# A change to a kernel

A Trainium2 kernel in raw Bass. Each change is traced through the code before it is run; then its result is given, and at the end why.

## The inputs

From the reference program:

~~~python
D_MODEL = 1024
BATCH = 1
SEQ = 256
DEPTH = 2
N_MIXERS = 2
N_RET = (DEPTH + 1) // 2
N_LRU = DEPTH // 2
RET_HEADS = D_MODEL // 256
RET_DK = 256
RET_DV = 2 * RET_DK
RET_QK_W = RET_HEADS * RET_DK
RET_V_W = RET_HEADS * RET_DV
RET_CHUNK = 128
ROPE_BASE = 10000.0
LRU_WIDTH = 1536
LRU_BLOCK = 256
LRU_BLOCKS = LRU_WIDTH // LRU_BLOCK
LRU_CONV = 4
LRU_C = 8.0
D_FF = ((8 * D_MODEL // 3 + 255) // 256) * 256
NORM_EPS = 1e-6
DEPTH_2 = 1
GRID_W = 64
CTX_LEN = 256
D_SSD = D_MODEL
SSD_HEADDIM = 64
SSD_HEADS = D_SSD // SSD_HEADDIM
SSD_GROUPS = 4
SSD_HEADS_PER_GROUP = SSD_HEADS // SSD_GROUPS
SSD_STATE = 128
CONV_W = 5
CHUNK = 128
CONV_DIM = D_SSD + 2 * SSD_GROUPS * SSD_STATE
D_FOURIER = D_MODEL // 2
FOURIER_GROUPS = 4
FOURIER_CH = D_FOURIER // FOURIER_GROUPS
D_MIX = D_SSD + D_FOURIER
D_PROJ = D_SSD + CONV_DIM + 2 * SSD_HEADS + D_FOURIER
N_EXPERT_GROUPS = 4
EXPERTS_PER_GROUP = 8
N_EXPERTS = N_EXPERT_GROUPS * EXPERTS_PER_GROUP
TOP_K_INNER = 2
def setup_inputs(seed=0):
    out = dict(first_inputs(seed))
    for name, value in second_inputs(seed + 1).items():
        if name != "x":
            out[name + "_2"] = value
    return out
def setup_inputs(seed=0):
    import zlib
    import numpy as np
    out = dict(_drawn_inputs(seed))
    spreads = {}
    factors = {'lru_gate_b': 14.461,
     'ctx_2': 4.232,
     'norm1_2': 2.885,
     'conv_b_2': 8.0,
     'd_skip_2': 200.0,
     'ssd_norm_2': 3.546,
     'b_rg_2': 21.957,
     'b_re_2': 18.345,
     'norm2_2': 3.251}
    for name, (base, spread) in spreads.items():
        noise = np.random.default_rng([zlib.crc32(name.encode()), seed]).standard_normal(out[name].shape)
        drawn = base * np.exp(spread * noise) if base else spread * noise
        out[name] = jnp.asarray(drawn.astype(out[name].dtype))
    for name, factor in factors.items():
        out[name] = (out[name] * factor).astype(out[name].dtype)
    return out
~~~

## The kernel

This version passes the check below. Parts that the changes do not touch are left out, as marked.

~~~python
from contextlib import ExitStack
import numpy as np
import concourse.bass as bass
from concourse import mybir
F32 = mybir.dt.float32
I32 = mybir.dt.int32
ALU = mybir.AluOpType
ACT = mybir.ActivationFunctionType
AX_X = mybir.AxisListType.X
P = 128
T = 256
D = 1024
KD = D // P
EPS = 1e-6
HEADS, DK, DV = 4, 256, 512
KV = HEADS * DV // P
LW = 1536
KL = LW // P
LCONV = 4
LPAD = LCONV - 1
FF = 2816
KF = FF // P
SH, SP_, SG_, SN = 16, 64, 4, 128
KX, KB = D // P, SG_ * SN // P
CONV = 5
CPAD = CONV // 2
ND = 2 * SH
FG = 4
NG, NJ, FE = 4, 8, 512
NE = NG * NJ
KE = FE // P
CAP = 64
UNIT = 4096
BPU = UNIT // P
RING = 6
ROT = 6
STAT, MODB = 6, 7
_VEC = [("norm_g", 8 * KD), ("lconv_w", LCONV * KL), ("lconv_b", KL), ("lgate_b", 2 * KL), ("a_param", KL),
# ... lines 39 to 45 left out
NVEC = _n
STREAM = [("mod", 0, 2), ("ret_q", 0, 2), ("ret_k", 0, 2), ("ret_g", 0, 4), ("ret_v", 0, 4), ("ret_out", 0, 4),
# ... lines 48 to 56 left out
DENSE = _n
EXPERT_UNITS = 3 * NE
BODY = 12
TILE, _seq = {}, []
def _tiles(name, n):
    _seq.extend((name, i) for i in range(n))
# ... lines 63 to 78 left out
TURN_LAG = 3
# ... lines 80 to 92 left out
def head_order():
    yield "cb", 0
    yield "row", 0
    yield "row", 1
    for h in range(SH):
        if h + 2 < SH:
            if (h + 2) % 4 == 0:
                yield "cb", (h + 2) // 4
            yield "row", h + 2
        yield "y", h
# ... lines 103 to 113 left out
def two_blocks(nc, a, out):
    ctx = ExitStack()
    with ctx:
        def sb(name, shape, dt=F32):
            return ctx.enter_context(nc.sbuf_tensor(name, shape, dt))
        def sem(name):
            return ctx.enter_context(nc.semaphore(name))
        ps = ctx.enter_context(nc.psum_tensor("ps", [P, 8, 512], F32))
        ring = [sb(f"ring{s}", [P, UNIT]) for s in range(RING)]
        X = sb("X", [P, KD, T])
        ones = sb("ones", [P, P])
        ident = sb("ident", [P, P])
        upper = sb("upper", [P, P])
        iota = sb("iota", [P, CAP])
        vec = sb("vec", [P, NVEC])
        cst = sb("cst", [P, 2560])
# ... lines 130 to 139 left out
        HM = sb("HM", [P, 2 * KD, T])
        SQ = sb("SQ", [P, KD, T])
        work = sb("work", [P, 13888])
        H, M = HM[:, 0:KD, :], HM[:, KD:2 * KD, :]
# ... lines 144 to 146 left out
        def cut(v, *dims):
            if len(dims) == 1:
                return v
            if len(dims) == 2:
                return v.rearrange("p (a b) -> p a b", b=dims[1])
            return v.rearrange("p (a b c) -> p a b c", b=dims[1], c=dims[2])
        def at(off, *dims, of=None):
            return cut((work if of is None else of)[:, off:off + int(np.prod(dims))], *dims)
        def col(name, i=0, n=1, rows=P):
            return vec[0:rows, VOFF[name][0] + i:VOFF[name][0] + i + n]
# ... lines 157 to 159 left out
        on = at(0, 4, 512, of=flat_sq)
# ... lines 161 to 171 left out
        def r_tiles(i, n=1):
            return M[:, i:i + n, :] if i < KD else lr_tail[:, i - KD:i - KD + n, :]
# ... lines 174 to 187 left out
        nega = at(448, 2, ND, of=small)
        xw = cut(flat_hm, 4, D)
        rmask, decm = at(0, 2, 2, 384, of=flat_hm), at(1536, 2, 2, 384, of=flat_hm)
        ce = at(3072, 2, 512, of=flat_hm)
        cbx = at(0, 2, 384)
        ccs = cst[:, 0:256]
        clx, slx = at(256, 2, T, of=flat_cst), at(768, 2, T, of=flat_cst)
        smask = at(1280, 2, 384, of=flat_cst)
        zz, spec = at(0, 2, 512, of=flat_hm), at(1024, 2, T, of=flat_hm)
        t_tok = cut(flat_hm[:, KD * T:2 * KD * T], 2, D)
        macc = SQ
        wroute = at(0, KD, NG + NE)
        logits = at(288, 2, NG + NE)
        posP, gateP = at(384, NE // 2, 4), at(448, NE // 2, 4)
        msk, gw, pos1 = at(512, 2, NE), at(576, 2, NE), at(640, 2, NE)
        rt = at(704, 24, 64)
        S2, SGb, SGt = at(2240, 2, T), at(2752, 2, T), at(3264, 2, T)
        xg = at(3776, KD, P)
        gs, hx = at(4800, 2, KE * CAP), at(5312, 2, KE * CAP)
        yp = at(5824, D)
        slot_full = [sem(f"slot_full{i}") for i in range(RING)]
        slot_used = [sem(f"slot_used{i}") for i in range(RING)]
        bank_full = [sem(f"bank_full{i}") for i in range(ROT)]
        bank_read = [sem(f"bank_read{i}") for i in range(ROT)]
        s = {n: sem(n) for n in (
            "ld_x", "ld_vec", "ld_glob", "ld_ret", "ld_ssd", "ld_ctx", "ld_wdt", "ld_wfour", "ld_route",
            "ones_set", "csil_ready", "sq_ready", "stats_full", "rstd_ready", "h_ready", "x_ready", "rope_done",
            "on_ready", "omv_ready", "ors_ready", "pads_zero", "uc_ready", "lsp_dve", "lsp_act", "a_ready",
            "th_ready", "lsq_arg", "lsq_ready", "go_ready", "mod_full", "mod_ready", "conv_ready", "wt_ready",
            "dt_dve", "dt_act", "dt_ready", "tok6_ready", "xw_ready", "ea_ready", "dec_ready",
            "m_ready", "even_head", "y_ready", "exp_arg", "exp_ready", "msk_ready", "route_ready", "moe_init",
            "eq_ready", "sel_ready", "gath_full", "xg_ready", "sc_full", "sc_free", "gu_full", "gs_ready",
            "hx_ready", "y_full", "yp_ready", "out_done", "dve_step", "act_step")}
        def bank(t):
            return ps[:, t % ROT, :]
        def await_room(pe, t):
            if t >= ROT:
                pe.wait_ge(bank_read[t % ROT], t // ROT)
        def await_full(eng, t):
            eng.wait_ge(bank_full[t % ROT], t // ROT + 1)
        def await_read(eng, t):
            eng.wait_ge(bank_read[t % ROT], t // ROT + 1)
        NORMS = [("h", 0), ("x", 0), ("h", 1), ("x", 1), ("h", 2), ("x", 2), ("h", 3), ("x", 3), ("h", 4), ("h", 5),
                 ("h", 6), ("h", 7), ("h", 8)]
        def await_norm(eng, n):
            kind, i = NORMS[n]
            eng.wait_ge(s["h_ready"] if kind == "h" else s["x_ready"], (KD if kind == "h" else 4) * (i + 1))
        block = ctx.enter_context(nc.Block())
        @block.sync
        def _(sp):
            sp.dma_start(vec[:, :], a["vec"]).then_inc(s["ld_vec"], 16)
            sp.dma_start(X[:, :, :], a["x"]).then_inc(s["ld_x"], 16)
            for u in range(DENSE):
                if u >= RING:
                    sp.wait_ge(slot_used[u % RING], u // RING)
                sp.dma_start(ring[u % RING][:, :], a["dense"][u]).then_inc(slot_full[u % RING], 16)
            def expert_round(r):
                with sp.Fori(0, EXPERT_UNITS // BODY) as b:
                    for j in range(BODY):
                        u = DENSE + j
                        sp.wait_ge(slot_used[u % RING], b * (BODY // RING) + r * (EXPERT_UNITS // RING) + u // RING)
                        sp.dma_start(ring[u % RING][:, :], a["experts"][bass.ds(b * BODY + j, 1)]
                                     .rearrange("u p n -> (u p) n")).then_inc(slot_full[u % RING], 16)
            expert_round(0)
            sp.wait_ge(s["route_ready"], 1)
            n_rounds = sp.value_load(rounds[0:1, 0:1], min_val=1, max_val=T // CAP)
            with sp.If(n_rounds > 1):
                with sp.Fori(1, n_rounds) as r:
                    expert_round(r)
            sp.wait_ge(s["h_ready"], KD * 9)
            sp.dma_start(out, H).then_inc(s["out_done"], 16)
            sp.wait_ge(s["out_done"], 16)
        @block.gpsimd
        def _(pool):
            pool.dma_start(cst[:, :], a["ret_cst"]).then_inc(s["ld_ret"], 16)
            pool.dma_start(iota[:, :], a["glob"][:, 0:CAP]).then_inc(s["ld_glob"], 16)
            pool.dma_start(ident[:, :], a["glob"][:, CAP:CAP + P]).then_inc(s["ld_glob"], 16)
            pool.dma_start(upper[:, :], a["glob"][:, CAP + P:CAP + 2 * P]).then_inc(s["ld_glob"], 16)
            pool.dma_start(wdt[:, :, :], a["wdt"]).then_inc(s["ld_wdt"], 16)
            await_read(pool, TILE["s3", 0])
            pool.dma_start(cst[:, 0:2048], a["ssd_cst"]).then_inc(s["ld_ssd"], 16)
            await_read(pool, TILE["ffn_out1", 3])
            pool.dma_start(ctxT, a["ctx"]).then_inc(s["ld_ctx"], 16)
            pool.wait_ge(s["tok6_ready"], 1)
            pool.dma_start(wfour, a["wfour"]).then_inc(s["ld_wfour"], 16)
            pool.wait_ge(s["y_ready"], KX)
            pool.dma_start(wroute, a["wroute"]).then_inc(s["ld_route"], 16)
        @block.tensor
        def _(pe):
            left = []
            def weights(name, i):
                u = UNIT_AT[name, i]
                pe.wait_ge(slot_full[u % RING], 16 * (u // RING + 1))
                if u:
                    left.append(slot_used[(u - 1) % RING])
                return ring[u % RING]
            def mm(o, l, r, start, stop, inc=None):
                i = pe.matmul(o, l, r, start=start, stop=stop)
                if left:
                    assert inc is None
                    i.then_inc(left.pop(), 1)
                elif inc is not None:
                    i.then_inc(inc, 1)
            def gemm(name, tile, mtiles, ktiles, src, ready=None, cols=T, per=2, first_block=0, first_tile=0):
                for m in range(mtiles):
                    t = TILE[tile, first_tile + m // per]
                    if m % per == 0:
                        await_room(pe, t)
                    for c in range(ktiles):
                        b = first_block + m * ktiles + c
                        if b % BPU == 0:
                            gemm.w = weights(name, b // BPU)
                        if m == 0 and ready is not None:
                            ready(c)
                        last = c == ktiles - 1 and (m % per == per - 1 or m == mtiles - 1)
                        mm(bank(t)[:, (m % per) * cols:(m % per + 1) * cols], gemm.w[:, (b % BPU) * P:(b % BPU + 1) * P],
                           src(c), c == 0, c == ktiles - 1, bank_full[t % ROT] if last else None)
            def modulation(i):
                w = weights("mod", i)
                if i == 0:
                    pe.wait_ge(s["csil_ready"], 1)
                for m in range(4):
                    for c in range(KD):
                        b = m * KD + c
                        mm(ps[:, MODB, (4 * i + m) * 2:(4 * i + m) * 2 + 2], w[:, b * P:(b + 1) * P], csil[:, c, :],
                           c == 0, c == KD - 1, s["mod_full"] if m == 3 and c == KD - 1 else None)
            def norm_sums(squares):
                for j in range(4):
                    squares(j)
                    for c in (2 * j, 2 * j + 1):
                        mm(ps[:, STAT, 0:T], ones[:, :], SQ[:, c, :], c == 0, c == KD - 1,
                           s["stats_full"] if c == KD - 1 else None)
            def squares_of_input(i):
                return lambda j: pe.wait_ge(s["sq_ready"], 4 * i + j + 1)
            def squares_of_tiles(name):
                return lambda j: await_read(pe, TILE[name, j])
            def h_tiles(i):
                return lambda c: pe.wait_ge(s["h_ready"], KD * i + c + 1)
            def turned(t, srcs, last=True):
                for n, src in enumerate(srcs):
                    i = pe.transpose(bank(t)[:, n * P:(n + 1) * P], src, ident[:, :])
                i.then_inc(bank_full[t % ROT], 1)
            modulation(0)
# ... lines 331 to 344 left out
            def scores(h):
                t = TILE[f"s{h}", 0]
                await_room(pe, t)
                pe.wait_ge(s["rope_done"], 4 + h + 1)
                for c in range(2):
                    mm(bank(t)[:, 0:T], k[:, 2 * h + c, 0:P], q[:, 2 * h + c, :], c == 0, c == 1)
                for c in range(2):
                    mm(bank(t)[:, T:T + P], k[:, 2 * h + c, P:T], q[:, 2 * h + c, P:T], c == 0, c == 1,
                       bank_full[t % ROT] if c == 1 else None)
            def values(h):
                await_read(pe, TILE[f"s{h}", 0])
                await_read(pe, TILE["v", 2 * h + 1])
                t0, t1 = TILE[f"o{h}", 0], TILE[f"o{h}", 1]
                await_room(pe, t0)
                mm(bank(t0), sT[:, h % 2, 0:P], v[:, 0, h * DV:(h + 1) * DV], True, True, bank_full[t0 % ROT])
                await_room(pe, t1)
                mm(bank(t1), sT[:, h % 2, P:T], v[:, 0, h * DV:(h + 1) * DV], True, False)
                mm(bank(t1), sT[:, h % 2, T:T + P], v[:, 1, h * DV:(h + 1) * DV], False, True, bank_full[t1 % ROT])
            def turn_head(h):
                for tau in range(2):
                    t = TILE[f"t{h}", tau]
                    await_room(pe, t)
                    await_read(pe, TILE[f"o{h}", tau])
                    turned(t, [on[:, (2 * h + tau) % 4, c * P:(c + 1) * P] for c in range(4)])
# ... lines 369 to 380 left out
            def ffn(layer, i):
                gemm(f"ffn_in{layer}", f"ffn_in{layer}", 2 * KF, KD, lambda c: H[:, c, :], h_tiles(i))
                gemm(f"ffn_out{layer}", f"ffn_out{layer}", KD, KF, lambda c: hidden[:, c, :],
                     lambda c: await_read(pe, TILE[f"ffn_in{layer}", c // 2 * 2 + 1]))
# ... lines 385 to 416 left out
            def turn(m):
                pe.wait_ge(s["wt_ready"], m + 1)
                t = TILE["turn", m]
                await_room(pe, t)
                blocks = [wctx[:, m % 2, 0:P], wctx[:, m % 2, P:T]]
                if m < KX:
                    blocks += [xs_lat[:, m, 0:P], xs_lat[:, m, P:T]]
                turned(t, blocks)
# ... lines 425 to 463 left out
            for kind, i in head_order():
# ... lines 465 to 470 left out
                elif kind == "row":
                    t = TILE["row", i]
                    await_room(pe, t)
                    for d in range(2):
                        n = d * SH + i
                        mm(bank(t)[:, d * T:(d + 1) * T], ident[0:ND, n:n + 1].to_broadcast([ND, P]), a_lat[:, :], True,
                           True, bank_full[t % ROT] if d == 1 else None)
                else:
# ... lines 479 to 488 left out
                    state_of = h0[:, i // 4, :]
                    lo = (i % 4) * SP_
                    mm(bank(t)[rows, 0:T], xh[0], dm[:, 0, 0:T], True, False)
                    mm(bank(t)[rows, 0:P], xh[0], dm[:, 0, T:T + P], False, False)
                    mm(bank(t)[rows, P:T], xh[1], dm[:, 1, 0:P], False, False)
                    mm(bank(t)[rows, 0:T], xh[1], dm[:, 1, P:P + T], False, False)
                    mm(bank(t)[rows, 0:T], state_of[:, lo:lo + SP_], ce[:, par, 0:T], False, False)
                    mm(bank(t)[rows, 0:T], state_of[:, 256 + lo:256 + lo + SP_], ce[:, par, T:2 * T], False, True,
                       bank_full[t % ROT] if i % 2 == 1 else s["even_head"])
            def fourier(g):
# ... lines 499 to 508 left out
                for n, (tau, part, tab) in enumerate(((0, 0, clx), (1, 0, clx), (0, 1, slx), (1, 1, slx))):
                    lo = tau * 256 + part * P
                    mm(bank(t + 1)[:, 0:T], zz[:, g % 2, lo:lo + P], tab[:, tau, :], n == 0, n == 3,
                       bank_full[(t + 1) % ROT] if n == 3 else None)
                await_room(pe, t + 2)
# ... lines 514 to 525 left out
            for tau in range(2):
                for half in range(2):
                    tt = TILE["t_tok", 2 * tau + half]
                    await_room(pe, tt)
                    turned(tt, [H[:, 4 * half + c, tau * P:(tau + 1) * P] for c in range(4)])
            await_room(pe, t)
            for tau in range(2):
                for c in range(KD):
                    mm(bank(t)[:, tau * 64:tau * 64 + NG + NE], H[:, c, tau * P:(tau + 1) * P], wroute[:, c, :],
                       c == 0, c == KD - 1, bank_full[t % ROT] if tau == 1 and c == KD - 1 else None)
            t = TILE["route", 1]
            await_room(pe, t)
            pe.wait_ge(s["msk_ready"], 1)
            mm(bank(t)[:, 0:NE], upper[:, :], msk[:, 0, :], True, True)
            mm(bank(t)[:, NE:2 * NE], ones[:, :], msk[:, 0, :], True, False)
            mm(bank(t)[:, NE:2 * NE], upper[:, :], msk[:, 1, :], False, True)
            mm(bank(t)[:, 2 * NE:3 * NE], ones[:, :], msk[:, 0, :], True, False)
            mm(bank(t)[:, 2 * NE:3 * NE], ones[:, :], msk[:, 1, :], False, True, bank_full[t % ROT])
            for j in range(4):
                await_read(pe, TILE["t_tok", j])
            pe.wait_ge(s["route_ready"], 1)
            pe.wait_ge(s["moe_init"], 1)
            n_rounds = pe.value_load(rounds[0:1, 0:1], min_val=1, max_val=T // CAP)
            def scatter(use0, n0, par):
                for part in range(4):
                    pe.wait_ge(s["sc_free"], use0 + (n0 + part + 1))
                    for m in range(2):
                        c = 2 * part + m
                        i = pe.matmul(ps[:, 6 + (n0 + part) % 2, m * T:(m + 1) * T], yp[:, c * P:(c + 1) * P],
                                      SGt[:, par, :], start=True, stop=True)
                    i.then_inc(s["sc_full"], 1)
            with pe.Fori(0, n_rounds) as r:
                with pe.Fori(0, EXPERT_UNITS // BODY) as b:
                    turns = r * (EXPERT_UNITS // BODY) + b
                    for par in range(2):
                        pair = turns * 2 + par
                        def expert_weights(j):
                            u = DENSE + 6 * par + j
                            pe.wait_ge(slot_full[u % RING], turns * (16 * BODY // RING) + 16 * (u // RING + 1))
                            left.append(slot_used[(u - 1) % RING])
                            return ring[u % RING]
                        pe.wait_ge(s["sel_ready"], pair + 1)
                        for c in range(KD):
                            for tau in range(2):
                                i = pe.matmul(ps[:, 2 + c // 4, (c % 4) * P:(c % 4 + 1) * P],
                                              t_tok[:, tau, c * P:(c + 1) * P], S2[:, par, tau * P:(tau + 1) * P],
                                              start=tau == 0, stop=tau == 1)
                        i.then_inc(s["gath_full"], 1)
                        pe.wait_ge(s["sc_free"], turns * 10 + (5 * par + 1))
                        for tau in range(2):
                            i = pe.transpose(ps[:, 6 + 5 * par % 2, tau * P:(tau + 1) * P],
                                             SGb[:, par, tau * P:(tau + 1) * P], ident[:, :])
                        i.then_inc(s["sc_full"], 1)
                        pe.wait_ge(s["yp_ready"], pair + 1)
                        scatter(turns * 10, 5 * par + 1, 1 - par)
                        pe.wait_ge(s["xg_ready"], pair * 2 + 2)
                        for e in range(2):
                            for up in range(2):
                                w = expert_weights(2 * e + up)
                                for m in range(KE):
                                    for c in range(KD):
                                        bk = m * KD + c
                                        mm(ps[:, e, (up * KE + m) * CAP:(up * KE + m + 1) * CAP],
                                           w[:, bk * P:(bk + 1) * P], xg[:, c, e * CAP:(e + 1) * CAP], c == 0,
                                           c == KD - 1, s["gu_full"] if up == 1 and m == KE - 1 and c == KD - 1 else None)
                        for e in range(2):
                            pe.wait_ge(s["hx_ready"], pair * 2 + (e + 1))
                            w = expert_weights(4 + e)
                            for c in range(KE):
                                for half in range(2):
                                    mm(ps[e * CAP:(e + 1) * CAP, 4 + half, :], hx[:, e, c * CAP:(c + 1) * CAP],
                                       w[:, c * D + half * 512:c * D + (half + 1) * 512], c == 0, c == KE - 1,
                                       s["y_full"] if e == 1 and c == KE - 1 and half == 1 else None)
            pe.wait_ge(s["yp_ready"], n_rounds * (NE // 2) + 1)
            scatter(n_rounds * (5 * NE // 2), 0, 1)
            norm_sums(squares_of_input(8))
        @block.scalar
        def _(act):
            steps = [0]
            def fn(o, i, f, inc=None, **kw):
                x = act.activation(o, i, f, **kw)
                if inc is not None:
                    x.then_inc(inc, 1)
                return x
            def settle(x):
                x.then_inc(s["act_step"], 1)
                steps[0] += 1
                act.wait_ge(s["act_step"], steps[0])
            def read(t, o, f=ACT.Copy, cols=512, **kw):
                await_full(act, t)
                fn(o, bank(t)[:, 0:cols], f, bank_read[t % ROT], **kw)
            def pairs(v, j):
                return v[:, 2 * j:2 * j + 2, :].rearrange("p a b -> p (a b)")
            def squares(src, ready):
                for j in range(4):
                    ready(j)
                    fn(pairs(SQ, j), pairs(src, j), ACT.Square, s["sq_ready"])
            def inv_rms(n):
                act.wait_ge(s["stats_full"], n + 1)
                if n:
                    await_norm(act, n - 1)
                settle(fn(lnb[:, :], ps[:, STAT, 0:T], ACT.Ln, scale=1.0 / D, bias=col("eps")))
                fn(rstd[:, :], lnb[:, :], ACT.Exp, s["rstd_ready"], scale=-0.5)
            def mixer_out(name):
                for j in range(4):
                    t = TILE[name, j]
                    await_full(act, t)
                    fn(pairs(M, j), bank(t), ACT.Copy)
                    fn(pairs(SQ, j), bank(t), ACT.Square, bank_read[t % ROT])
            def x_after(i):
                return lambda j: act.wait_ge(s["x_ready"], 4 * i + j + 1)
            act.wait_ge(s["ld_vec"], 16)
            fn(csil[:, :, :].rearrange("p a b -> p (a b)"), col("c", 0, 2 * KD), ACT.Silu, s["csil_ready"])
            act.wait_ge(s["ld_x"], 16)
            squares(X, lambda j: None)
# ... lines 641 to 645 left out
            for j in range(8):
                read(TILE["g", j], pairs(sg, j), ACT.Silu)
            for j in range(8):
                h, tau = divmod(j, 2)
# ... lines 650 to 658 left out
            def ffn(layer):
                for j in range(KF // 2):
                    tg, tu = TILE[f"ffn_in{layer}", 2 * j], TILE[f"ffn_in{layer}", 2 * j + 1]
                    if j >= 2:
                        await_read(act, tu - 4)
                    read(tg, act2[:, j % 2, :], ACT.Silu)
                mixer_out(f"ffn_out{layer}")
            ffn(0)
# ... lines 667 to 670 left out
            for j in range(KL // 2):
                t = TILE["lru_u", j]
                await_full(act, t)
                fn(upad[:, 2 * j:2 * j + 2, LPAD:], cut(bank(t), 2, T), ACT.Copy, bank_read[t % ROT])
            for j in range(KL // 2):
                read(TILE["lru_y", j], pairs(gy, j), ACT.Gelu_apprx_tanh)
# ... lines 677 to 714 left out
            def padded(m):
                t = TILE["ssd_in", m]
                await_full(act, t)
                if m >= 3:
                    act.wait_ge(s["conv_ready"], m - 2)
                if m < KX + KB:
                    fn(pad3[:, m % 3, :, CPAD:CPAD + T], cut(bank(t), 2, T), ACT.Copy, bank_read[t % ROT])
                else:
                    fn(pad3[:, m % 3, 1, CPAD:CPAD + T], bank(t)[:, 0:T], ACT.Copy, bank_read[t % ROT])
            def silu_tile(m):
                act.wait_ge(s["conv_ready"], m + 1)
                o = xs_lat[:, m, :] if m < KX else b_lat[:, m - KX, :] if m < KX + KB else c_lat[:, m - KX - KB, :]
                if m < KX + KB:
                    fn(wctx[:, m % 2, :], conv2[:, m % 2, 0, :], ACT.Silu)
                fn(o, conv2[:, m % 2, 1, :], ACT.Silu, s["wt_ready"])
            def turned_tile(m):
                t = TILE["turn", m]
                await_full(act, t)
                if m < KX:
                    fn(xs_tok[:, :, m * P:(m + 1) * P], cut(bank(t), 4, P), ACT.Copy, bank_read[t % ROT])
                else:
                    g = m - KX
                    fn(b_tok[:, :, g * P:(g + 1) * P], cut(bank(t)[:, 0:T], 2, P), ACT.Copy, bank_read[t % ROT])
            for m in range(KX + KB):
                padded(m)
# ... lines 740 to 749 left out
            for j in range(4):
                read(TILE["ssd_z", j], pairs(mix, j), ACT.Silu)
            for j in range(2):
                read(TILE["ssd_f", j], pairs(mix, 4 + j))
# ... lines 754 to 782 left out
            def fourier(g):
                t = TILE["dft", 3 * g]
                read(t, zz[:, g % 2, :])
                read(t + 1, spec[:, g % 2, :], cols=T)
                read(t + 2, mix[:, KX + g, :], cols=T)
# ... lines 788 to 792 left out
            inv_rms(11)
            for tau in range(2):
                for half in range(2):
                    read(TILE["t_tok", 2 * tau + half], t_tok[:, tau, half * 512:(half + 1) * 512])
            act.wait_ge(s["exp_arg"], 1)
            fn(rt[:, 1, 0:8], rt[:, 0, 0:8], ACT.Exp, s["exp_ready"])
            act.wait_ge(s["exp_arg"], 2)
            fn(rt[:, 14, 0:2], rt[:, 13, 0:2], ACT.Exp, s["exp_ready"])
            act.wait_ge(s["route_ready"], 1)
            n_rounds = act.value_load(rounds[0:1, 0:1], min_val=1, max_val=T // CAP)
            with act.Fori(0, n_rounds) as r:
                with act.Fori(0, EXPERT_UNITS // BODY) as b:
                    for par in range(2):
                        pair = r * (NE // 2) + b * 2 + par
                        act.wait_ge(s["gath_full"], pair + 1)
                        for half in range(2):
                            fn(xg[:, 4 * half:4 * half + 4, :].rearrange("p a b -> p (a b)"), ps[:, 2 + half, :], ACT.Copy,
                               s["xg_ready"])
                        for e in range(2):
                            act.wait_ge(s["gu_full"], pair * 2 + (e + 1))
                            fn(gs[:, e, :], ps[:, e, 0:KE * CAP], ACT.Silu, s["gs_ready"])
                        act.wait_ge(s["y_full"], pair + 1)
                        fn(yp, ps[:, 4:6, :].rearrange("p a b -> p (a b)"), ACT.Copy, s["yp_ready"])
            squares(X, x_after(4))
            inv_rms(12)
        @block.vector
        def _(dve):
            steps = [0]
            def settle(x):
                x.then_inc(s["dve_step"], 1)
                steps[0] += 1
                dve.wait_ge(s["dve_step"], steps[0])
            def tt(o, x, y, op, inc=None):
                i = dve.tensor_tensor(out=o, in0=x, in1=y, op=op)
                if inc is not None:
                    i.then_inc(inc, 1)
                return i
            def ts(o, x, s1, op0, s2=None, op1=None, inc=None):
                i = dve.tensor_scalar(o, x, s1, s2, op0, op1) if op1 is not None else dve.tensor_scalar(o, x, s1, None, op0)
                if inc is not None:
                    i.then_inc(inc, 1)
                return i
            def stt(o, x, sc, y, op0, op1, inc=None):
                i = dve.scalar_tensor_tensor(out=o, in0=x, scalar=sc, in1=y, op0=op0, op1=op1)
                if inc is not None:
                    i.then_inc(inc, 1)
                return i
            MUL, ADD, SUB, MAX, EQ = ALU.mult, ALU.add, ALU.subtract, ALU.max, ALU.is_equal
            def log1p_end(e, w, l, x, o):
                settle(ts(w, w, 1.0, SUB))
                settle(stt(o, w, 0.0, w, EQ, ADD))
                settle(dve.reciprocal(o, o))
                settle(tt(o, o, e, MUL))
                settle(tt(o, o, l, MUL))
                settle(stt(w, w, 0.0, e, EQ, MUL))
                settle(tt(o, o, w, ADD))
                settle(stt(o, x, 0.0, o, MAX, ADD))
            def normed(n, src, dst, gain, shift=None):
                dve.wait_ge(s["rstd_ready"], n + 1)
                for c in range(KD):
                    if shift is None:
                        stt(dst(c), src(c), gain(c), rstd[:, :], MUL, MUL, s["h_ready"])
                    else:
                        settle(stt(dst(c), src(c), gain(c), rstd[:, :], MUL, MUL))
                        ts(dst(c), dst(c), shift(c), ADD, inc=s["h_ready"])
            def add_normed(n, gain):
                dve.wait_ge(s["rstd_ready"], n + 1)
                for j in range(4):
                    for c in (2 * j, 2 * j + 1):
                        i = stt(M[:, c, :], M[:, c, :], gain(c), rstd[:, :], MUL, MUL)
                    settle(i)
                    x2 = X[:, 2 * j:2 * j + 2, :]
                    tt(x2, x2, M[:, 2 * j:2 * j + 2, :], ADD, s["x_ready"])
            def gain_of(i):
                return lambda c: col("norm_g", i * KD + c)
# ... lines 868 to 892 left out
            def decayed(h):
                t = TILE[f"s{h}", 0]
                await_full(dve, t)
                tt(sT[:, h % 2, :], bank(t)[:, 0:384], decay[:, h, :], MUL, bank_read[t % ROT])
            def head_norm(h):
                for tau in range(2):
                    j, t = 2 * h + tau, TILE[f"o{h}", tau]
                    await_full(dve, t)
                    settle(dve.bn_stats(ost[:, j, :], bank(t)))
                    dve.bn_aggr(omv[:, j, :], ost[:, j, :]).then_inc(s["omv_ready"], 1)
                for tau in range(2):
                    j, t = 2 * h + tau, TILE[f"o{h}", tau]
                    dve.wait_ge(s["ors_ready"], j + 1)
                    ts(on[:, j % 4, :], bank(t), omv[:, j, 0:1], SUB, ors[:, j:j + 1], MUL, bank_read[t % ROT])
            def gated(h):
                for tau in range(2):
                    t = TILE[f"t{h}", tau]
                    await_full(dve, t)
                    if h == 0:
                        for j in range(8):
                            await_read(dve, TILE["g", j])
                    g4 = sg[:, 4 * h:4 * h + 4, tau * P:(tau + 1) * P]
                    tt(g4, g4, cut(bank(t), 4, P), MUL, bank_read[t % ROT])
# ... lines 916 to 920 left out
            def ffn(layer):
                for j in range(KF // 2):
                    tg, tu = TILE[f"ffn_in{layer}", 2 * j], TILE[f"ffn_in{layer}", 2 * j + 1]
                    await_read(dve, tg)
                    await_full(dve, tu)
                    tt(hidden[:, 2 * j:2 * j + 2, :], cut(act2[:, j % 2, :], 2, T), cut(bank(tu), 2, T), MUL,
                       bank_read[tu % ROT])
# ... lines 928 to 941 left out
            def four(v, n):
                return v[:, 4 * n:4 * n + 4, :]
# ... lines 944 to 1032 left out
            for d in range(2):
                for tau in range(2):
                    w16 = tok6[:, 4 + tau, d * SH:(d + 1) * SH].unsqueeze(2).to_broadcast([P, SH, SP_])
                    tt(cut(xw[:, 2 * d + tau, :], SH, SP_), cut(xs_tok[:, tau, :], SH, SP_), w16, MUL, s["xw_ready"])
            def y_out(pair):
                t = TILE["y", pair]
                await_full(dve, t)
                yx = xs_lat[:, pair, :]
                stt(yx, yx, col("d_skip", pair), bank(t)[:, 0:T], MUL, ADD, bank_read[t % ROT])
                await_read(dve, t)
                if pair == 0:
                    for j in range(4):
                        await_read(dve, TILE["ssd_z", j])
                tt(yx, yx, mix[:, pair, :], MUL, s["y_ready"])
            dve.wait_ge(s["ld_ssd"], 16)
            await_full(dve, TILE["state", SG_ - 1])
            for h in range(SH):
                if h % 4 == 0:
# ... lines 1051 to 1057 left out
                    dve.tensor_copy(cbx[:, 1, 0:P], bk[:, T + P:2 * T])
                    dve.tensor_copy(cbx[:, 1, P:384], bk[:, T:2 * T]).then_inc(bank_read[t % ROT], 1)
                    await_read(dve, t)
                t = TILE["row", h]
# ... lines 1062 to 1092 left out
            dve.memset(macc[:, :, :], 0.0)
            dve.memset(yp, 0.0).then_inc(s["yp_ready"], 1)
            dve.memset(SGt[:, 0, :], 0.0).then_inc(s["sc_free"], 1)
            dve.memset(SGt[:, 1, :], 0.0).then_inc(s["sc_free"], 1)
            t = TILE["route", 0]
            await_full(dve, t)
            bias = col("b_route", 0, NG + NE).unsqueeze(1).to_broadcast([P, 2, NG + NE])
            tt(logits[:, :, :], cut(bank(t)[:, 0:128], 2, 64)[:, :, 0:NG + NE], bias, ADD, bank_read[t % ROT])
            await_read(dve, t)
            def wide(x, n):
                return x.unsqueeze(2).to_broadcast([P, 2, n])
            def reduce(o, x, op):
                return dve.tensor_reduce(o, x, AX_X, op)
            def first_max(o, x, top, tmp, n):
                settle(reduce(top, x, MAX))
                settle(tt(o, x, wide(top, n), EQ))
                settle(tt(o, o, col("desc", NJ - n, n).unsqueeze(1).to_broadcast([P, 2, n]), MUL))
                settle(reduce(tmp, o, MAX))
                settle(tt(o, o, wide(tmp, n), EQ))
            def r2(i):
                return rt[:, i, 0:2]
            def r2n(i, n):
                return cut(rt[:, i, 0:2 * n], 2, n)
# ... lines 1116 to 1119 left out
            pick = rt[:, 16, 0:64].rearrange("p (t j g) -> p t j g", t=2, g=NG)
            le = logits[:, :, NG:NG + NE].rearrange("p t (g j) -> p t j g", g=NG)
            for tau in range(2):
                i = tt(pick[:, tau], le[:, tau], og[:, tau:tau + 1, :].to_broadcast([P, NJ, NG]), MUL)
# ... lines 1124 to 1152 left out
            dve.wait_ge(s["msk_ready"], 1)
            settle(stt(pos1[:, :, :], cut(bank(t)[:, 0:2 * NE], 2, NE), 1.0, msk[:, :, :], ADD, MUL))
            pP = posP.rearrange("p a (t e) -> p t a e", t=2)
            gP = gateP.rearrange("p a (t e) -> p t a e", t=2)
            for tau in range(2):
                ts(pP[:, tau], cut(pos1[:, tau, :], NE // 2, 2), 1.0, SUB)
                i = ts(gP[:, tau], cut(gw[:, tau, :], NE // 2, 2), 1.0, MUL)
            settle(i)
            settle(reduce(rt[:, 22, 0:1], bank(t)[:, 2 * NE:3 * NE], MAX))
            settle(ts(rt[:, 22, 1:2], rt[:, 22, 0:1], float(CAP), ALU.is_gt, 1.0, ADD))
            for n in range(2, T // CAP):
                settle(stt(rt[:, 22, 1:2], rt[:, 22, 0:1], float(CAP * n), rt[:, 22, 1:2], ALU.is_gt, ADD))
            dve.tensor_copy(rounds[:, 0:1], rt[:, 22, 1:2]).then_inc(s["route_ready"], 1)
            dve.wait_ge(s["route_ready"], 1)
            ts(rt[:, 23, 0:1], rt[:, 22, 0:1], 1.0, MUL, inc=s["moe_init"])
            n_rounds = dve.value_load(rounds[0:1, 0:1], min_val=1, max_val=T // CAP)
            iota4 = iota[:, :].unsqueeze(1).to_broadcast([P, 4, CAP])
            def scatter_add(use0, n0):
                for part in range(4):
                    dve.wait_ge(s["sc_full"], use0 + (n0 + part + 1))
                    m2 = macc[:, 2 * part:2 * part + 2, :]
                    tt(m2, m2, cut(ps[:, 6 + (n0 + part) % 2, :], 2, T), ADD, s["sc_free"])
            with dve.Fori(0, n_rounds) as r:
                with dve.Fori(0, EXPERT_UNITS // BODY) as b:
                    turns = r * (EXPERT_UNITS // BODY) + b
                    for par in range(2):
                        pair = turns * 2 + par
                        lo4 = b * 8 + 4 * par
                        pc = posP.rearrange("p a b -> p (a b)")[:, bass.ds(lo4, 4)].unsqueeze(2).to_broadcast([P, 4, CAP])
                        gc = gateP.rearrange("p a b -> p (a b)")[:, bass.ds(lo4, 4)].unsqueeze(2).to_broadcast([P, 4, CAP])
                        tt(cut(S2[:, par, :], 4, CAP), iota4, pc, EQ, s["eq_ready"])
                        dve.wait_ge(s["eq_ready"], pair + 1)
                        tt(cut(SGb[:, par, :], 4, CAP), cut(S2[:, par, :], 4, CAP), gc, MUL, s["sel_ready"])
                        dve.wait_ge(s["sc_full"], turns * 10 + (5 * par + 1))
                        dve.tensor_copy(SGt[:, par, :], ps[:, 6 + 5 * par % 2, 0:T]).then_inc(s["sc_free"], 1)
                        scatter_add(turns * 10, 5 * par + 1)
                        for e in range(2):
                            dve.wait_ge(s["gs_ready"], pair * 2 + (e + 1))
                            tt(hx[:, e, :], gs[:, e, :], ps[:, e, KE * CAP:2 * KE * CAP], MUL, s["hx_ready"])
                dve.wait_ge(s["hx_ready"], r * NE + NE)
                ts(posP.rearrange("p a b -> p (a b)"), posP.rearrange("p a b -> p (a b)"), float(CAP), SUB,
                   inc=s["moe_init"])
                dve.wait_ge(s["moe_init"], r + 2)
            scatter_add(n_rounds * (5 * NE // 2), 0)
            dve.wait_ge(s["sc_free"], n_rounds * (5 * NE // 2) + 6)
            for c in range(KD):
                stt(X[:, c, :], macc[:, c, :], mod[:, 5 * KD + c, 0:1], X[:, c, :], MUL, ADD,
                    s["x_ready"] if c % 2 == 1 else None)
            normed(12, lambda c: X[:, c, :], lambda c: H[:, c, :], lambda c: col("final", c))
def _units(x):
    n = -(-x.shape[1] // UNIT)
    if n * UNIT != x.shape[1]:
        x = np.concatenate([x, np.zeros((P, n * UNIT - x.shape[1]), x.dtype)], 1)
    return x.reshape(P, n, UNIT).transpose(1, 0, 2)
def _blocks(w, tiles=None):
    kt, mt = w.shape[0] // P, w.shape[1] // P
    x = w.reshape(kt, P, mt, P).transpose(1, 2, 0, 3)
    if tiles is not None:
        x = x[:, tiles]
    return _units(x.reshape(P, -1))
def _rows(w):
    return w.reshape(-1, P, w.shape[1]).transpose(1, 0, 2)
def _cols(x):
    return np.moveaxis(x.reshape(*x.shape[:-1], -1, P), -1, 0).reshape(P, -1)
def _constants():
    f = np.float32
# ... lines 1219 to 1222 left out
    ret[:, 0:512] = np.tile(np.cos(ang), 2)
    ret[:, 512:1024] = np.tile(np.sin(ang), 2)
# ... lines 1225 to 1243 left out
    glob = np.concatenate([np.tile(np.arange(CAP, dtype=f), (P, 1)), np.eye(P, dtype=f),
                           np.triu(np.ones((P, P), f), 1)], 1)
    return ret, ssd, glob
def _layout(i):
    one = {n: np.asarray(x) for n, x in i.items()}
    wr = one["ret_w_in"][0]
    lo = 2 * HEADS * DK
    hv = HEADS * DV
    ffn_order = [t for j in range(KF // 2) for t in (2 * j, 2 * j + 1, KF + 2 * j, KF + 2 * j + 1)]
    gate = one["lru_gate_w"][0]
    gate_units = []
    for u in range(2):
        x = gate[:, 3 * u:3 * u + 3].reshape(2, 3, 2, P, 2, P)
        gate_units.append(_units(x.transpose(3, 1, 0, 4, 2, 5).reshape(P, -1)))
    wi = one["w_in_2"][0]
    z0, x0 = 0, D
    b0 = x0 + D
    c0 = b0 + SG_ * SN
    t0 = c0 + SG_ * SN
    f0 = t0 + ND
    parts = {
        "mod": _blocks(one["w_mod_2"][0]),
        "ret_q": _blocks(wr[:, 0:D]), "ret_k": _blocks(wr[:, D:lo]), "ret_g": _blocks(wr[:, lo + hv:]),
        "ret_v": np.concatenate([_units(_rows(wr[:, lo + h * DV:lo + (h + 1) * DV]).reshape(P, -1)) for h in range(HEADS)]),
        "ret_out": _blocks(one["ret_w_out"][0]),
        "lru_y": _blocks(one["lru_w_in"][0][:, 0:LW]), "lru_u": _blocks(one["lru_w_in"][0][:, LW:]),
        "lru_gate": np.concatenate(gate_units), "lru_out": _blocks(one["lru_w_out"][0]),
        "ssd_xs": _blocks(wi[:, x0:b0]), "ssd_b": _blocks(wi[:, b0:c0]), "ssd_c": _blocks(wi[:, c0:t0]),
        "ssd_z": _blocks(wi[:, z0:x0]), "ssd_f": _blocks(wi[:, f0:]), "mix_out": _blocks(one["w_out_2"][0]),
    }
    for layer in range(2):
        parts[f"ffn_in{layer}"] = _blocks(one["ffn_w_in"][layer], ffn_order)
        parts[f"ffn_out{layer}"] = _blocks(one["ffn_w_out"][layer])
    dense = np.concatenate([parts[name][first:first + n] for name, first, n in STREAM])
    experts = []
    for e in range(0, NE, 2):
        for x in (e, e + 1):
            experts += [_blocks(one["w_eg_2"][0, x]), _blocks(one["w_eu_2"][0, x])]
        experts += [_units(_rows(one["w_ed_2"][0, x]).reshape(P, -1)) for x in (e, e + 1)]
    vec = np.zeros((P, NVEC), np.float32)
    def put(name, x, rows=P):
        off, n = VOFF[name]
        vec[0:rows, off:off + n] = x
    put("norm_g", _cols(one["norm_g"]))
    put("lconv_w", _cols(one["lru_conv_w"][0]))
    put("lconv_b", _cols(one["lru_conv_b"][0]))
    put("lgate_b", _cols(one["lru_gate_b"][0].reshape(2, LW)))
    put("a_param", _cols(one["lru_a_param"][0]))
    put("b_mod", _cols(one["b_mod_2"][0]))
    put("norm1", _cols(one["norm1_2"][0]))
    put("conv_w", _cols(one["conv_w_2"][0]))
    put("conv_b", _cols(one["conv_b_2"][0]))
    put("d_skip", _cols(np.repeat(one["d_skip_2"][0], SP_)))
    put("ssd_norm", _cols(one["ssd_norm_2"][0]))
    put("norm2", _cols(one["norm2_2"][0]))
    put("final", _cols(one["final_norm_2"]))
    put("c", np.stack([_cols(one["c_2"][0]), _cols(one["c_ctx_2"])], 2).reshape(P, -1))
    put("b_route", np.broadcast_to(np.concatenate([one["b_rg_2"][0], one["b_re_2"][0].reshape(-1)]), (P, NG + NE)))
    put("dt_bias", one["dt_bias_2"][0].reshape(ND, 1), ND)
    put("a_log", one["a_log_2"][0].reshape(ND, 1), ND)
    put("eps", np.float32(EPS))
    put("desc", np.arange(NJ, 0, -1, dtype=np.float32))
    put("forward", np.ones((SH, 1), np.float32), SH)
    put("backward", (np.arange(ND) >= SH).astype(np.float32)[:, None], ND)
    ret, ssd, glob = _constants()
    wroute = np.concatenate([one["w_rg_2"][0], one["w_re_2"][0].transpose(1, 0, 2).reshape(D, NE)], 1)
    return {
        "vec": vec, "x": _rows(one["x"][0].T), "ctx": _rows(one["ctx_2"][0].T), "dense": dense,
        "experts": np.concatenate(experts), "ret_cst": ret, "ssd_cst": ssd, "glob": glob,
        "wdt": _rows(wi[:, t0:f0]), "wfour": one["w_four_2"][0].transpose(1, 0, 2), "wroute": _rows(wroute),
    }
def kernel(**inputs):
    from concourse import bacc
    from concourse.bass_utils import run_bass_kernel_spmd
    nc = bacc.Bacc("TRN2", target_bir_lowering=False, num_devices=1)
    arrays = {f"in_{n}": np.ascontiguousarray(x) for n, x in _layout(inputs).items()}
    dram = {n[3:]: nc.dram_tensor(n, x.shape, F32, kind="ExternalInput").ap() for n, x in arrays.items()}
    out = nc.dram_tensor("out", (P, KD, T), F32, kind="ExternalOutput").ap()
    two_blocks(nc, dram, out)
    y = run_bass_kernel_spmd(nc, [arrays], core_ids=[0]).results[0]["out"]
    return np.ascontiguousarray(y.transpose(2, 1, 0)).reshape(1, T, D)
~~~

## The check

Each version is built for the chip and then run in the instruction-level simulator with its race detector on. The run must end, and the outputs must be finite and agree with the reference within bounds. A version can fail by a data race, a semaphore race, a deadlock, NaN or inf, wrong values, a read of memory that it has not written, or a refusal by the build. The simulator fills memory that was never written with NaN and refuses most reads of bytes that still belong to an earlier tile.

## Change 1, to the kernel above

~~~diff
--- before.py
+++ after.py
@@ -203,7 +203,7 @@
         rt = at(704, 24, 64)
         S2, SGb, SGt = at(2240, 2, T), at(2752, 2, T), at(3264, 2, T)
         xg = at(3776, KD, P)
-        gs, hx = at(4800, 2, KE * CAP), at(5312, 2, KE * CAP)
+        gs, hs, hT = at(4800, FE), at(5312, FE), at(6848, KE, P)
         yp = at(5824, D)
         slot_full = [sem(f"slot_full{i}") for i in range(RING)]
         slot_used = [sem(f"slot_used{i}") for i in range(RING)]
@@ -217,7 +217,7 @@
             "dt_dve", "dt_act", "dt_ready", "tok6_ready", "xw_ready", "ea_ready", "dec_ready",
             "m_ready", "even_head", "y_ready", "exp_arg", "exp_ready", "msk_ready", "route_ready", "moe_init",
             "eq_ready", "sel_ready", "gath_full", "xg_ready", "sc_full", "sc_free", "gu_full", "gs_ready",
-            "hx_ready", "y_full", "yp_ready", "out_done", "dve_step", "act_step")}
+            "hs_ready", "ht_full", "ht_ready", "y_full", "yp_ready", "out_done", "dve_step", "act_step")}
         def bank(t):
             return ps[:, t % ROT, :]
         def await_room(pe, t):
@@ -571,6 +571,14 @@
                                               t_tok[:, tau, c * P:(c + 1) * P], S2[:, par, tau * P:(tau + 1) * P],
                                               start=tau == 0, stop=tau == 1)
                         i.then_inc(s["gath_full"], 1)
+                        pe.wait_ge(s["xg_ready"], pair * 2 + 2)
+                        for up in range(2):
+                            w = expert_weights(2 * up), expert_weights(2 * up + 1)
+                            for c in range(KD):
+                                for e in range(2):
+                                    mm(ps[e * CAP:(e + 1) * CAP, up, :], xg[:, c, e * CAP:(e + 1) * CAP],
+                                       w[e][:, c * FE:(c + 1) * FE], c == 0, c == KD - 1,
+                                       s["gu_full"] if e == 1 and c == KD - 1 else None)
                         pe.wait_ge(s["sc_free"], turns * 10 + (5 * par + 1))
                         for tau in range(2):
                             i = pe.transpose(ps[:, 6 + 5 * par % 2, tau * P:(tau + 1) * P],
@@ -578,23 +586,18 @@
                         i.then_inc(s["sc_full"], 1)
                         pe.wait_ge(s["yp_ready"], pair + 1)
                         scatter(turns * 10, 5 * par + 1, 1 - par)
-                        pe.wait_ge(s["xg_ready"], pair * 2 + 2)
-                        for e in range(2):
-                            for up in range(2):
-                                w = expert_weights(2 * e + up)
-                                for m in range(KE):
-                                    for c in range(KD):
-                                        bk = m * KD + c
-                                        mm(ps[:, e, (up * KE + m) * CAP:(up * KE + m + 1) * CAP],
-                                           w[:, bk * P:(bk + 1) * P], xg[:, c, e * CAP:(e + 1) * CAP], c == 0,
-                                           c == KD - 1, s["gu_full"] if up == 1 and m == KE - 1 and c == KD - 1 else None)
-                        for e in range(2):
-                            pe.wait_ge(s["hx_ready"], pair * 2 + (e + 1))
-                            w = expert_weights(4 + e)
-                            for c in range(KE):
-                                for half in range(2):
-                                    mm(ps[e * CAP:(e + 1) * CAP, 4 + half, :], hx[:, e, c * CAP:(c + 1) * CAP],
-                                       w[:, c * D + half * 512:c * D + (half + 1) * 512], c == 0, c == KE - 1,
+                        pe.wait_ge(s["hs_ready"], pair + 1)
+                        for c in range(KE):
+                            i = pe.transpose(ps[:, 2, c * P:(c + 1) * P], hs[:, c * P:(c + 1) * P], ident[:, :])
+                        i.then_inc(s["ht_full"], 1)
+                        pe.wait_ge(s["ht_ready"], pair + 1)
+                        w = expert_weights(4), expert_weights(5)
+                        for c in range(KE):
+                            for half in range(2):
+                                for e in range(2):
+                                    lo = c * D + half * 512
+                                    mm(ps[e * CAP:(e + 1) * CAP, 4 + half, :], hT[:, c, e * CAP:(e + 1) * CAP],
+                                       w[e][:, lo:lo + 512], c == 0, c == KE - 1,
                                        s["y_full"] if e == 1 and c == KE - 1 and half == 1 else None)
             pe.wait_ge(s["yp_ready"], n_rounds * (NE // 2) + 1)
             scatter(n_rounds * (5 * NE // 2), 0, 1)
@@ -808,9 +811,10 @@
                         for half in range(2):
                             fn(xg[:, 4 * half:4 * half + 4, :].rearrange("p a b -> p (a b)"), ps[:, 2 + half, :], ACT.Copy,
                                s["xg_ready"])
-                        for e in range(2):
-                            act.wait_ge(s["gu_full"], pair * 2 + (e + 1))
-                            fn(gs[:, e, :], ps[:, e, 0:KE * CAP], ACT.Silu, s["gs_ready"])
+                        act.wait_ge(s["gu_full"], pair * 2 + 1)
+                        fn(gs, ps[:, 0, :], ACT.Silu, s["gs_ready"])
+                        act.wait_ge(s["ht_full"], pair + 1)
+                        fn(hT[:, :, :].rearrange("p a b -> p (a b)"), ps[:, 2, :], ACT.Copy, s["ht_ready"])
                         act.wait_ge(s["y_full"], pair + 1)
                         fn(yp, ps[:, 4:6, :].rearrange("p a b -> p (a b)"), ACT.Copy, s["yp_ready"])
             squares(X, x_after(4))
@@ -1183,13 +1187,13 @@
                         tt(cut(S2[:, par, :], 4, CAP), iota4, pc, EQ, s["eq_ready"])
                         dve.wait_ge(s["eq_ready"], pair + 1)
                         tt(cut(SGb[:, par, :], 4, CAP), cut(S2[:, par, :], 4, CAP), gc, MUL, s["sel_ready"])
+                        dve.wait_ge(s["gs_ready"], pair + 1)
+                        dve.wait_ge(s["gu_full"], pair * 2 + 2)
+                        tt(hs, gs, ps[:, 1, :], MUL, s["hs_ready"])
                         dve.wait_ge(s["sc_full"], turns * 10 + (5 * par + 1))
                         dve.tensor_copy(SGt[:, par, :], ps[:, 6 + 5 * par % 2, 0:T]).then_inc(s["sc_free"], 1)
                         scatter_add(turns * 10, 5 * par + 1)
-                        for e in range(2):
-                            dve.wait_ge(s["gs_ready"], pair * 2 + (e + 1))
-                            tt(hx[:, e, :], gs[:, e, :], ps[:, e, KE * CAP:2 * KE * CAP], MUL, s["hx_ready"])
-                dve.wait_ge(s["hx_ready"], r * NE + NE)
+                dve.wait_ge(s["sel_ready"], (r + 1) * (NE // 2))
                 ts(posP.rearrange("p a b -> p (a b)"), posP.rearrange("p a b -> p (a b)"), float(CAP), SUB,
                    inc=s["moe_init"])
                 dve.wait_ge(s["moe_init"], r + 2)
@@ -1277,9 +1281,8 @@
     dense = np.concatenate([parts[name][first:first + n] for name, first, n in STREAM])
     experts = []
     for e in range(0, NE, 2):
-        for x in (e, e + 1):
-            experts += [_blocks(one["w_eg_2"][0, x]), _blocks(one["w_eu_2"][0, x])]
-        experts += [_units(_rows(one["w_ed_2"][0, x]).reshape(P, -1)) for x in (e, e + 1)]
+        for name in ("w_eg_2", "w_eu_2", "w_ed_2"):
+            experts += [_units(_rows(one[name][0, x]).reshape(P, -1)) for x in (e, e + 1)]
     vec = np.zeros((P, NVEC), np.float32)
     def put(name, x, rows=P):
         off, n = VOFF[name]
~~~

### Trace

1. Hunks in order.
 - Buffers: `gs` becomes 4800..5312, `hs` 5312..5824, new `hT` 6848..7360 of `work`; `yp` stays 5824..6848.
 - Semaphores: `hx_ready` goes; `hs_ready`, `ht_full`, `ht_ready` come.
 - PE: gate and up products move ahead of the SGb transpose and scatter, with `xg` stationary and weights moving, into banks 0 and 1; weights are taken in pairs.
 - PE: the old gate/up and down blocks give way to a transpose of `hs` into bank 2, then the down product from `hT` into banks 4 and 5, weights again in pairs.
 - ACT: one Silu over bank 0, then a copy of bank 2 to `hT`.
 - DVE: `hs` is formed before the `sc_full` wait; the end-of-round wait uses `sel_ready`.
 - Host: expert order becomes g0, g1, u0, u1, d0, d1, all by `_rows`.

2. Space and layout. `hT` is 4·128 = 512 columns, ending at 7360 of 13888, and begins where `yp` ends (5824 + 1024 = 6848), so it overlaps none of the printed MoE cuts. `_rows` of a 1024×512 weight gives [128, 8, 512] = 4096 per partition, one unit; `w[e][:, c * FE:(c + 1) * FE]` is K tile c. The down weight is [128, 4, 1024], and `lo = c * D + half * 512` matches. Unit j=0,1 are gates, 2,3 ups, 4,5 downs: `expert_weights(2 * up)` and `(2 * up + 1)` agree.

3. Operands and PSUM. The gate product has lhsT `xg[:, c, e*64:(e+1)*64]` (K=128, M=64) and N=512, filling one bank on partitions 0–63 or 64–127. Two groups are interleaved in one bank; does the start of e=1 clear the bits of e=0? The Trainium skill's PSUM page makes the cleared region bank × written quadrants. Quadrants 0–1 and 2–3 are disjoint, so each group keeps its sum. The down product interleaves likewise, in banks 4 and 5. The four transposes into bank 2 do not accumulate across one another.

4. Bank reuse. Bank 0 of pair n is read by ACT's Silu; PE writes it again only after `xg_ready` of pair n+1, which ACT posts later in its in-order queue. Bank 1 is read by DVE under `hs_ready`, awaited by PE in the same pair at `pe.wait_ge(s["hs_ready"], pair + 1)`. Bank 2: the transposes follow PE's `xg_ready` wait for pair*2+2, so both gather copies are done; the next gather follows the `ht_ready` wait. Banks 4–5: PE has waited for `yp_ready` pair+1, the previous evacuation. No collision appears.

5. SBUF reuse. `gs` of pair n+1 is written after `gu_full` of n+1, which PE reaches after `hs_ready` of n. `hs` is rewritten after `gu_full` of n+1, behind the earlier transposes on PE, which complete in program order. `hT` is rewritten after `ht_full` of n+1, behind the pair-n down matmuls. `yp` is rewritten after `y_full`, behind the scatter. Each new buffer is written before its reader's wait is met.

6. Waits in a circle? Pair 0: DVE posts `sel_ready`=1; PE gathers; ACT posts `xg_ready`=2; PE posts `gu_full`=1, then 2; ACT posts `gs_ready`=1; DVE posts `hs_ready`=1 and waits for `sc_full`=1. PE finds `sc_free` ≥ 1 from the memsets, transposes SGb, scatters with DVE's help, sees `hs_ready`, and so on through `ht_ready`, `y_full`, `yp_ready`=2. The next pair repeats this. No cycle appears, provided weights arrive. At the round's end `sel_ready` reaches (r+1)·16, and `posP` is read only by the EQ instruction that precedes each `sel_ready`, so the subtraction is covered.

7. Weight ring. `expert_weights(j)` does `left.append(slot_used[(u - 1) % RING])`: taking unit u schedules the release of unit u−1, and `mm` attaches `i.then_inc(left.pop(), 1)` to the next matmul issued. That protocol holds when u−1 has been read completely before u is taken. Is that so with `w = expert_weights(2 * up), expert_weights(2 * up + 1)`?

8. By hand, par=0, up=0, with U = DENSE. First call: `left` = [slot of U−1]. Second call: `left` = [slot of U−1, slot of U]. First matmul is c=0, e=0, reading `w[0]`, the ring slot of U. `left.pop()` takes the last entry, so this matmul's completion increments `slot_used[U % 6]`. The second matmul, c=0, e=1, releases U−1. The loops then continue with c=1..7, and each c reads `w[0][:, c*512:(c+1)*512]` from slot U: seven further reads after its release.

9. Does anything else hold SP back? SP's loop for u = U+6 waits on `slot_used[u % RING]` at the count meaning that U's slot has been released. SP issues in order, so U+5 comes first, needing the slot of U−1; that arrives with the second matmul. After two of the sixteen gate matmuls SP may therefore issue both U+5 and U+6, and the latter is `dma_start(ring[U % 6], ...)` over all 4096 columns. No SP wait stands on any later PE event. The matmuls c=1..7 of e=0 and this DMA touch the same bytes with nothing ordering them. U+6 exists: there are 96 units a round.

10. Could the counts hide it? Each unit still gives exactly one increment, merely early, and all come from PE, so the semaphore values stay consistent and no wait hangs. At up=1 the calls release U+1 (finished, correct) and U+2 (in use). In the down stage they release U+3 (finished) and U+4 (in use for c=0..3). The `assert inc is None` holds because `left` is drained by c=0 while `inc` is given only at the last c. The fault thus recurs three times in each pair, middle trips included; only the final pair of the last round has no refill left to collide.

11. Effect on values. A 2 MiB refill takes microseconds, and by the matmul timing the seven remaining reads may or may not lose to it, so wrong numbers are possible. The missing order exists on every schedule.

12. Weighing. Buffers, banks, handshakes, layout and operand shapes hold up. The paired taking of weights releases a ring slot after its first matmul, and SP's next DMA into that slot is unordered with the remaining reads. This is first met at the first expert pair, ahead of any comparison of outputs. The forecast is a data race on the ring buffer.

Verdict before the run: it fails with a data race (chance of passing: 3 in 100).

### Result

The version failed with a data race.

~~~text
RaceCondition: Single-core race (core 0)
WRITE(ring5) without proper synchronization with prior op READ(ring5) which is PE instruction #2990, but this WRITE is only synchronized with PE instructions through #2989. The current op is SDMA packets on HWDGE queue of SP (qSPDynamicHW) engines 0,1,2,3,4,5,6,7,8,9,10,11,12,13,14,15 (#91 on engine 0).
Prior Instruction I-4054 :  PE Matmult out=[dt.float32@ps_set:[[4096, 64], [1, 512]]] in=[dt.float32@ring5_set+512:[[4096, 128], [1, 512]], dt.float32@work_set+3904:[[13888, 128], [1, 64]]] start_tensor_calc=False stop_tensor_calc=False tile_size=(128, 64) tile_position=(0, 0) 
Current Instruction I-280 :  SP DMACopy out=[dt.float32@ring5_set:[[4096, 128], [1, 4096]], R64[SP_bcreg0_lo:SP_bcreg0_hi]] in=[dt.float32@in_experts_set:R[SP_tmp_278][[4096, 128], [1, 4096]], R64[SP_bcreg0_lo:SP_bcreg0_hi]] queue=qSPDynamicHW mode=Copy oob_is_err=True cce_op=AluOpType.bypass single_packet=False ant_dge_precooked=True  update:S[slot_full5]+=16
Prior Instruction Traceback:
  File
~~~

## Trying a fix

Steps 8 to 10 found this. The message's `ring5` read at +512, with `work` at 3904, is the gate matmul c=1, e=0, PE #2990; SP's refill is ordered only through #2989. Each pair's first unit must be released by its own last reader, in the down stage too.

~~~diff
--- before.py
+++ after.py
@@ -563,5 +563,6 @@
                             u = DENSE + 6 * par + j
                             pe.wait_ge(slot_full[u % RING], turns * (16 * BODY // RING) + 16 * (u // RING + 1))
-                            left.append(slot_used[(u - 1) % RING])
+                            if j % 2 == 0:
+                                left.append(slot_used[(u - 1) % RING])
                             return ring[u % RING]
                         pe.wait_ge(s["sel_ready"], pair + 1)
@@ -579,5 +580,6 @@
                                     mm(ps[e * CAP:(e + 1) * CAP, up, :], xg[:, c, e * CAP:(e + 1) * CAP],
                                        w[e][:, c * FE:(c + 1) * FE], c == 0, c == KD - 1,
-                                       s["gu_full"] if e == 1 and c == KD - 1 else None)
+                                       (s["gu_full"] if e == 1 else slot_used[(DENSE + 2 * up) % RING])
+                                       if c == KD - 1 else None)
                         pe.wait_ge(s["sc_free"], turns * 10 + (5 * par + 1))
                         for tau in range(2):
@@ -599,5 +601,6 @@
                                     mm(ps[e * CAP:(e + 1) * CAP, 4 + half, :], hT[:, c, e * CAP:(e + 1) * CAP],
                                        w[e][:, lo:lo + 512], c == 0, c == KE - 1,
-                                       s["y_full"] if e == 1 and c == KE - 1 and half == 1 else None)
+                                       (s["y_full"] if e == 1 else slot_used[(DENSE + 4) % RING])
+                                       if c == KE - 1 and half == 1 else None)
             pe.wait_ge(s["yp_ready"], n_rounds * (NE // 2) + 1)
             scatter(n_rounds * (5 * NE // 2), 0, 1)
~~~

Now the second unit of a pair is released at the next pair's first matmul, and the first unit by the last e=0 matmul that reads it. Each slot still gets one increment per unit, since `6 * par` leaves the index modulo `RING` unchanged, so SP's counts hold. `left` is empty wherever an `inc` is passed. The remaining risk is a second fault hidden behind the race, such as earlier use of columns 6848 to 7360 in lines left out. Chance of passing: 88 in 100.

The patched version passed the check.

The run confirms that the release of each pair's first unit now follows its last read, which cures the fault; the patched version was not run on a chip. Unit U's refill now waits for the fifteenth of sixteen matmuls. Two statements need correcting. "must be released by its own last reader": a later release would do if it still comes before PE waits for the unit that refills the slot. So would a `for e` loop directly outside the `c` loop, inside `for up` in the gate and up stage, that takes one unit each time. "one increment per unit": the very last unit gets none.

## Why change 1 failed

A release must follow the last read of its slot. The rule is in the code: SP refills a slot on the count of `slot_used` alone. Before the change each unit was fully read before the next was taken, so `left.append(slot_used[(u - 1) % RING])` always queued a finished unit.

A chip is exposed too: the Trainium skill's architecture page calls unsynchronised access to the same memory a real hazard. Whether bytes go wrong was not run.

The trace in hindsight. The forecast was right, by the right cause. Steps 7 to 9 decided it, and they hold.

Step 10 is false in "Each unit still gives exactly one increment, merely early": only U, U+2 and U+4 of a pair are released early; U+1, U+3 and U+5 are released after their last read, and the last unit of the last round gets no increment, because nothing is taken after it. No SP wait needs that one.

The message settles the missing order; step 11's doubt about values stays open. The patched version keeps the buffers, banks, handshakes and host layout of change 1, and its pass supports steps 3 to 6 in the simulator.

To carry over. When a change alters the order in which ring slots are taken or read, as by taking several before using any, check which slot each take releases and at which instruction, and that the slot's last read is complete when that release fires.
